# A change to a kernel

A Trainium2 kernel in raw Bass for eight cores. Each change is traced through the code before it is run; then its result is given, and at the end why.

## The inputs

From the reference program:

~~~python
D_MODEL = 2048
BATCH = 1
SEQ = 8192
DEPTH = 1
PLE_DIM = 256
CONV_A_WIDTH = 1024
CONV_A_K = 3
CONF_WIDTH = 1024
CONF_K = 31
D_FF = -(-8 * D_MODEL // (3 * 256)) * 256
EPS = 1e-6
LN_EPS = 1e-5
IN_SPLIT_SIZES = (
    CONV_A_WIDTH,
    CONV_A_WIDTH,
    CONV_A_WIDTH,
    CONF_WIDTH,
    CONF_WIDTH,
    D_MODEL,
    D_MODEL,
)
IN_COLS = sum(IN_SPLIT_SIZES)
def setup_inputs(seed: int = 0) -> dict:
    key = jax.random.key(seed)
    ks = jax.random.split(key, 24)
    f32 = jnp.float32
    L = DEPTH
    def nrm(k, shape, scale):
        return jax.random.normal(k, shape, f32) * scale
    def gain(k, shape):
        return 1.0 + 0.02 * jax.random.normal(k, shape, f32)
    return {
        "x": jax.random.normal(ks[0], (BATCH, SEQ, D_MODEL), f32),
        "p": jax.random.normal(ks[1], (DEPTH, BATCH, SEQ, PLE_DIM), f32),
        "g_mix": gain(ks[2], (L, D_MODEL)),
        "w_in": nrm(ks[3], (L, D_MODEL, IN_COLS), D_MODEL ** -0.5),
        "conv_a_w": nrm(ks[4], (L, CONV_A_K, CONV_A_WIDTH), CONV_A_K ** -0.5),
        "w_out_a": nrm(ks[5], (L, CONV_A_WIDTH, D_MODEL), CONV_A_WIDTH ** -0.5),
        "b_glu": nrm(ks[6], (L, 2 * CONF_WIDTH), 0.02),
        "conf_dw_w": nrm(ks[7], (L, CONF_K, CONF_WIDTH), CONF_K ** -0.5),
        "conf_dw_b": nrm(ks[8], (L, CONF_WIDTH), 0.02),
        "conf_ln_g": gain(ks[9], (L, CONF_WIDTH)),
        "conf_ln_b": nrm(ks[10], (L, CONF_WIDTH), 0.02),
        "w_pw_b": nrm(ks[11], (L, CONF_WIDTH, D_MODEL), CONF_WIDTH ** -0.5),
        "b_pw_b": nrm(ks[12], (L, D_MODEL), 0.02),
        "w_o": nrm(ks[13], (L, D_MODEL, D_MODEL), D_MODEL ** -0.5),
        "g_ffn": gain(ks[14], (L, D_MODEL)),
        "w_gate": nrm(ks[15], (L, D_MODEL, D_FF), D_MODEL ** -0.5),
        "w_up": nrm(ks[16], (L, D_MODEL, D_FF), D_MODEL ** -0.5),
        "w_down": nrm(ks[17], (L, D_FF, D_MODEL), D_FF ** -0.5),
        "g_ple": gain(ks[18], (L, D_MODEL)),
        "w_ple_gate": nrm(ks[19], (L, D_MODEL, D_MODEL), D_MODEL ** -0.5),
        "w_ple_proj": nrm(ks[20], (L, PLE_DIM, D_MODEL), PLE_DIM ** -0.5),
        "g_final": gain(ks[21], (D_MODEL,)),
    }
~~~

## The kernel

This version passes the check below. Parts that the changes do not touch are left out, as marked.

~~~python
import numpy as np
import concourse.bass as bass
import concourse.mybir as mybir
from concourse.bass_utils import run_bass_kernel_spmd
F32 = mybir.dt.float32
BF16 = mybir.dt.bfloat16
AF = mybir.ActivationFunctionType
ALU = mybir.AluOpType
NCORES = 8
D = 2048
SEQ = 8192
T = SEQ // NCORES
HALO = 32
TE = T + HALO
KC = D // 128
CW = 1024
NJ = CW // 128
DFF = 5632
NF = DFF // 128
PLE = 256
EPS = 1e-6
LN_EPS = 1e-5
NP = 4
TP = TE // NP
HP = HALO // NP
TQ = T // NP
SLOT = 2048
NBASE = 10
NRING = 18
BLOCKS = [4, 8, 8, 8, 8, 8]
BLK0 = [sum(BLOCKS[:b]) for b in range(len(BLOCKS))]
LASTB = len(BLOCKS) - 1
# ... lines 33 to 57 left out
PLAN = _plan()
PIDX = {nm: i for i, nm in enumerate(PLAN)}
NLOAD = len(PLAN)
NPRE = PIDX[("fg", 0)]
WTOT = NLOAD * SLOT
CBASE = {"ah": 0, "ab": 8, "ac": 16, "gv": 24, "gg": 32, "ga": 40, "gb": 56}
def _kc(w):
    k, c = w.shape
    return w.reshape(k // 128, 128, c).transpose(1, 0, 2).reshape(128, -1)
# ... lines 67 to 93 left out
P_BV, P_BG, P_CA, P_DWB, P_LNG, P_LNB, P_BPW, P_G = 0, 8, 16, 40, 72, 104, 136, 152
P_HM = P_G + 64
NPRM = P_HM + HALO
def _fm(v, n):
    return np.asarray(v, np.float32).reshape(n, 128).T
def _ph(v):
    return np.tile(np.asarray(v, np.float32).reshape(CW // 32, 32).T, (NP, 1))
def _prep_prm(conv_a_w, b_glu, conf_dw_b, conf_ln_g, conf_ln_b, b_pw_b, gains):
    prm = np.zeros((128, NPRM), np.float32)
    prm[:, P_BV:P_BV + 8] = _fm(b_glu[:CW], 8)
    prm[:, P_BG:P_BG + 8] = _fm(b_glu[CW:], 8)
    prm[:, P_CA:P_CA + 24] = conv_a_w.reshape(3, 8, 128).transpose(2, 1, 0).reshape(128, 24)
    prm[:, P_DWB:P_DWB + 32] = _ph(conf_dw_b)
    prm[:, P_LNG:P_LNG + 32] = _ph(conf_ln_g)
    prm[:, P_LNB:P_LNB + 32] = _ph(conf_ln_b)
    prm[:, P_BPW:P_BPW + 16] = _fm(b_pw_b, 16)
    for n in range(4):
        prm[:, P_G + 16 * n:P_G + 16 * n + 16] = _fm(gains[n], 16)
    return prm
DS = list(range(-8, 1))
ND = len(DS)
def _prep_taps(conf_dw_w):
    w = np.asarray(conf_dw_w, np.float32).reshape(31, CW // 32, 32)
    tab = np.zeros((NP, 32, CW // 32, ND, NP), np.float32)
    for di, d in enumerate(DS):
        for p in range(NP):
            for q in range(NP):
                k = 30 + 4 * d + p - q
                if 0 <= k <= 30:
                    tab[p, :, :, di, q] = w[k].T
    return tab.reshape(128, -1)
# ... lines 125 to 145 left out
REL = _last_uses()
def _slots():
    at, prev, holder = [], [], {}
    for i in range(NLOAD):
        if i < NPRE:
            s = i % NBASE
        else:
            q = (i - NPRE) % NRING
            s = (NPRE + q) % NBASE if q < NBASE else q
        at.append(s)
        prev.append(holder.get(s, -1 if s >= NBASE else None))
        holder[s] = i
    return at, prev
SLOT_OF, PREV = _slots()
USES = {}
for _i in range(NLOAD):
    USES[_i] = sum(1 for _q in range(_i + 1) if SLOT_OF[_q] == SLOT_OF[_i])
TG = [(0, 384), (384, 384), (768, 256)]
def build():
    nc = bass.Bass("TRN2", target_bir_lowering=False)
    x_d = nc.dram_tensor("x_ph", [128, NP, KC, TP], F32, kind="ExternalInput").ap()
    xr_d = nc.dram_tensor("x_res", [128, KC, T], F32, kind="ExternalInput").ap()
    p_d = nc.dram_tensor("p_c", [128, 2, T], F32, kind="ExternalInput").ap()
    w_d = nc.dram_tensor("wflat", [128, WTOT], F32, kind="ExternalInput").ap()
    tab_d = nc.dram_tensor("taps", [128, 32 * ND * NP], F32, kind="ExternalInput").ap()
    prm_d = nc.dram_tensor("prm", [128, NPRM], F32, kind="ExternalInput").ap()
    out_d = nc.dram_tensor("out", [128, KC, T], F32, kind="ExternalOutput").ap()
    NB4 = 53200
    big = nc.alloc_sbuf_tensor("big", [128, NB4], F32)
    def reg(off, nbytes, dt=F32):
        assert off % 4 == 0 and nbytes % 4 == 0 and (off + nbytes) <= NB4 * 4, (off, nbytes)
        v = big[:, off // 4:(off + nbytes) // 4]
        return v.bitcast(BF16) if dt == BF16 else v
    O_NT, O_YA, O_VP, O_M, O_P = 40960, 74752, 91136, 123904, 156672
    O_S = O_P + 10944
# ... lines 181 to 188 left out
    hT = reg(O_NT, 65536).rearrange("p (k t) -> p k t", k=16)
    hgA = reg(O_NT + 65536, 16384, BF16).rearrange("p (k t) -> p k t", k=8)
    hgB = reg(O_S, 16384, BF16).rearrange("p (k t) -> p k t", k=8)
    def hg(c):
        return hgA[:, c, :] if c < 8 else hgB[:, c - 8, :]
    prm = reg(O_P, NPRM * 4)
# ... lines 195 to 198 left out
    rb = reg(O_P + 6720, 4096)
# ... lines 200 to 210 left out
    NDG = len(dg)
# ... lines 212 to 240 left out
    pgs = [reg(O_S + 24576 + 2048 * i, 2048) for i in range(2)]
    psg = [reg(O_S + 28672 + 2048 * i, 2048) for i in range(2)]
    ptp = sr
    sqp = [reg(O_S + 16384 + 2048 * i, 2048) for i in range(2)]
    accp = reg(O_S + 20480, 4096)
    bank = [nc.alloc_psum_tensor(f"bank{i}", [128, 512], F32) for i in range(8)]
    sem = nc.alloc_semaphore
# ... lines 248 to 263 left out
                                                        sem("l_inv"), sem("l_nm"))
    z_mul, z_add, z_v = sem("z_mul"), sem("z_add"), sem("z_v")
    ga_dve, gb_dve = sem("ga_dve"), sem("gb_dve")
    ga_full, ga_act, ya_full, ya_dve = sem("ga_full"), sem("ga_act"), sem("ya_full"), sem("ya_dve")
    gb_full, gb_act, yb_full, yb_dve, s_m = sem("gb_full"), sem("gb_act"), sem("yb_full"), sem("yb_dve"), sem("s_m")
    o_full, o_dve, o_hg, o_sq, o_acc = sem("o_full"), sem("o_dve"), sem("o_hg"), sem("o_sq"), sem("o_acc")
    n_ss, n_std, n_inv = sem("n_ss"), sem("n_std"), sem("n_inv")
    fg_full, fg_dve, f_sl, f_sr, fu_full, fu_dve = (sem("fg_full"), sem("fg_dve"), sem("f_sl"), sem("f_sr"), sem("fu_full"),
                                                    sem("fu_dve"))
    fd_full, fd_dve, d_hg, d_sq, d_acc = sem("fd_full"), sem("fd_dve"), sem("d_hg"), sem("d_sq"), sem("d_acc")
    pg_full, pg_dve, pg_act, pp_full, pp_dve, p_h = (sem("pg_full"), sem("pg_dve"), sem("pg_act"), sem("pp_full"), sem("pp_dve"),
                                                     sem("p_h"))
    p_gn, p_sq2, y_pool = sem("p_gn"), sem("p_sq2"), sem("y_pool")
    p_sq, p_acc, y_ss, y_std, y_inv, y_out = sem("p_sq"), sem("p_acc"), sem("y_ss"), sem("y_std"), sem("y_inv"), sem("y_out")
    def loaded(nm):
        i = PIDX[nm]
        return d_w[SLOT_OF[i]], 16 * USES[i]
    def wt(nm, k):
        return slots[SLOT_OF[PIDX[nm]]].rearrange("p (k c) -> p k c", k=k)
    order = [(0, 0), (0, 1), (1, 0), (1, 1), (0, 2), (1, 2), (2, 0), (2, 1), (2, 2), (0, 3), (1, 3), (2, 3)]
    order += [(j, h) for j in range(3, NJ) for h in range(NP)]
    def nb(j, h):
        return order.index((j, h))
    def released(i):
        kind, k = PLAN[i]
# ... lines 289 to 317 left out
    def down(b):
        n = 16 // BLOCKS[b]
        if b == LASTB:
            return [(c, tt) for tt in range(2) for c in range(16)]
        return [(n * q + s, tt) for q in range(16 // n) for tt in range(2) for s in range(n)]
    def mm(e, out, pairs):
        r = None
        n = len(pairs)
        for i, (l, rh) in enumerate(pairs):
            r = e.matmul(out, lhsT=l, rhs=rh, start=(i == 0), stop=(i == n - 1))
        return r
    half = [slice(0, 512), slice(512, 1024)]
    main = slice(HP, TP)
    def xh(kc, tt):
        return xg[:, kc, 2 * tt:2 * tt + 2, main]
    def rh(tt):
        return rq[:, 2 * tt:2 * tt + 2, main]
    def v2(ap):
        return ap.rearrange("p (q t) -> p q t", q=2)
    A3 = [(slice(0, 2), main, 0, 512), (slice(2, 3), slice(HP - 1, TP), 512, TQ + 1), (slice(3, 4), slice(HP - 1, TP), 513 + TQ, TQ + 1)]
    def tensor_program(e):
        e.wait_ge(s_cst, 1)
        def gg(j, h):
            n = nb(j, h)
            if h == 0:
                e.wait_ge(*loaded(("gg", j)))
            if n >= 3:
                e.wait_ge(gg_dve, n - 2)
            w = wt(("gg", j), 16)
            for kc in range(16):
                if j == 0:
                    e.wait_ge(x_g, 16 * h + kc + 1)
                r = e.matmul(bank[n % 3][:, 0:TP], lhsT=w[:, kc, :], rhs=xg[:, kc, h, :], start=(kc == 0), stop=(kc == 15))
            r.then_inc(gg_full, 1)
        def gv(j, h):
            n = nb(j, h)
            if h == 0:
                e.wait_ge(*loaded(("gv", j)))
            if n >= 3:
                e.wait_ge(gv_dve, n - 2)
            w = wt(("gv", j), 16)
            mm(e, bank[3 + n % 3][:, 0:TP], [(w[:, kc, :], xg[:, kc, h, :]) for kc in range(16)]).then_inc(gv_full, 1)
        def xsum(h):
            e.wait_ge(x_add, 3 * h + 3)
            if h >= 2:
                e.wait_ge(x_std, h - 1)
            mm(e, bank[6 + h % 2][:, 0:TP], [(ones, xacc[h % 2][:, k, :]) for k in range(4)]).then_inc(x_ss, 1)
        def conv_b(j):
            e.wait_ge(d_up[j % 4], 256 * (j // 4 + 1))
            for g in range(4):
                i = 4 * j + g
                e.wait_ge(s_diag, i + 1)
                if j and g % 2 == 0:
                    e.wait_ge(cv_act, 4 * (j - 1) + g + 2)
                w = dg[i % NDG]
                r = mm(e, bank[6 + g // 2][:, TQ * (g % 2):TQ * (g % 2 + 1)],
                       [(w[:, di, :], up[:, j % 4, g, HP + d:HP + d + TQ]) for di, d in enumerate(DS)])
                if g % 2:
                    r.then_inc(cv_full, 1)
# ... lines 377 to 407 left out
        def sums():
            e.wait_ge(v_s1, 10)
            e.wait_ge(v_s2, 10)
            mm(e, bank[6][:, 0:TQ], [(bones, s1[:, 0:TQ])])
            mm(e, bank[7][:, 0:TQ], [(bones, s2[:, 0:TQ])]).then_inc(l_full, 1)
# ... lines 413 to 446 left out
        for c in range(KC):
# ... lines 448 to 463 left out
            for tt in range(2):
                if c:
                    e.wait_ge(gb_dve, 2 * (c - 1) + tt + 1)
                mm(e, bank[4 + tt][:, :], [(w[:, kc, :], xh(kc, tt)) for kc in range(16)]).then_inc(gb_full, 1)
            e.wait_ge(*loaded(("yb", c // 2)))
            w = wt(("yb", c // 2), 16)
# ... lines 470 to 472 left out
            for tt in range(2):
                if c:
                    e.wait_ge(yb_dve, 2 * (c - 1) + tt + 1)
                mm(e, bank[6 + tt][:, :], [(w[:, 8 * (c % 2) + k, :], vT[:, k, half[tt]]) for k in range(8)]).then_inc(yb_full, 1)
        e.wait_ge(ga_dve, 32)
        e.wait_ge(ya_dve, 32)
# ... lines 479 to 495 left out
        for b, nblock in enumerate(BLOCKS):
            for f in range(BLK0[b], BLK0[b] + nblock):
                for tt in range(2):
# ... lines 499 to 511 left out
                    if i == 0:
                        for s in range(2):
                            e.wait_ge(o_acc, 31 + s)
                            e.matmul(bank[6 + s][:, :], lhsT=ones, rhs=acco[:, half[s]], start=True, stop=True).then_inc(n_ss, 1)
                    if tt == 0:
                        e.wait_ge(*loaded(("fu", f)))
                    if i >= 2:
                        e.wait_ge(fu_dve, i - 1)
                    w = wt(("fu", f), 16)
                    mm(e, bank[2 + tt][:, :], [(w[:, kc, :], hg(kc)[:, half[tt]]) for kc in range(16)]).then_inc(fu_full, 1)
            if b == 0:
                e.wait_ge(n_std, 2)
            n = 16 // nblock
            for gi, (c, tt) in enumerate(down(b)):
# ... lines 526 to 535 left out
                   ).then_inc(fd_full, 1)
                if b == LASTB and gi == 20:
                    e.wait_ge(fg_dve, 2 * NF)
                    e.wait_ge(d_acc, 16)
                    e.matmul(bank[0][:, :], lhsT=ones, rhs=accd[:, half[0]], start=True, stop=True).then_inc(n_ss, 1)
        e.wait_ge(fd_dve, 32 * len(BLOCKS))
        g = 0
        for tg, (t0, tn) in enumerate(TG):
            ts = slice(t0, t0 + tn)
            for c in range(KC):
                if tg == 0:
                    e.wait_ge(*loaded(("pg", c)))
                if g >= 3:
                    e.wait_ge(pg_dve, g - 2)
                w = wt(("pg", c), 16)
                for kc in range(16):
                    if g == 0 and kc == 0:
                        e.wait_ge(d_hg, 16)
                    if tg == 1 and c == 0 and kc == 0:
                        e.wait_ge(d_hg, 32)
                    r = e.matmul(bank[1 + g % 3][:, 0:tn], lhsT=w[:, kc, :], rhs=hg(kc)[:, ts], start=(kc == 0), stop=(kc == 15))
                r.then_inc(pg_full, 1)
                if tg == 0 and c % 8 == 0:
                    e.wait_ge(*loaded(("pp", c // 8)))
                if g == 0:
                    e.wait_ge(d_p, 16)
                if g >= 3:
                    e.wait_ge(pp_dve, g - 2)
                w = wt(("pp", c // 8), 16)
                mm(e, bank[4 + g % 3][:, 0:tn], [(w[:, 2 * (c % 8) + k, :], pT[:, k, ts]) for k in range(2)]).then_inc(pp_full, 1)
                if g == 1:
                    e.wait_ge(d_acc, 32)
                    e.matmul(bank[7][:, :], lhsT=ones, rhs=accd[:, half[1]], start=True, stop=True).then_inc(n_ss, 1)
                if tg and c == 2:
                    q0, qn = TG[tg - 1]
                    e.wait_ge(p_acc, 16 * tg)
                    e.wait_ge(n_std, 4)
                    if tg == 2:
                        e.wait_ge(y_std, 1)
                    e.matmul(bank[0][:, 0:qn], lhsT=ones, rhs=accp[:, q0:q0 + qn], start=True, stop=True).then_inc(y_ss, 1)
                g += 1
        q0, qn = TG[2]
        e.wait_ge(p_acc, 46)
        e.matmul(bank[7][:, 0:qn], lhsT=ones, rhs=accp[:, q0:q0 + qn], start=True, stop=False)
        e.wait_ge(p_sq, 47)
        e.matmul(bank[7][:, 0:qn], lhsT=ones, rhs=sqp[0][:, 0:qn], start=False, stop=False)
        e.wait_ge(p_sq2, 1)
        e.matmul(bank[7][:, 0:qn], lhsT=ones, rhs=sqp[1][:, 0:qn], start=False, stop=True).then_inc(y_ss, 1)
    def gpsimd_program(e):
        e.dma_start(out=slots[0], in_=w_d[:, 0:SLOT]).then_inc(d_w[0], 16)
        e.memset(ones, 1.0)
        e.memset(epsr, EPS)
# ... lines 588 to 599 left out
        def load():
            i = at[0]
            at[0] = i + 1
            if PREV[i] == -1:
                e.wait_ge(o_full, 32)
            elif PREV[i] is not None:
                e.wait_ge(*released(PREV[i]))
            e.dma_start(out=slots[SLOT_OF[i]], in_=w_d[:, i * SLOT:(i + 1) * SLOT]).then_inc(d_w[SLOT_OF[i]], 16)
        def loads_after(nm):
            while at[0] < NLOAD:
                p = PREV[at[0]]
                if p == -1:
                    if REL[nm] < REL[("o", KC - 1)]:
                        return
                elif p is not None and REL[PLAN[p]] > REL[nm]:
                    return
                load()
# ... lines 617 to 630 left out
        def diag(i):
            if i >= NDG:
                q = i - NDG
                e.wait_ge(cv_full, 2 * (q // 4) + q % 4 // 2 + 1)
            e.tensor_tensor(out=dg[i % NDG].rearrange("p d (q c) -> p (d q) c", q=NP), in0=mk3,
                            in1=tab[:, i, :].unsqueeze(2).to_broadcast([128, ND * NP, 32]), op=ALU.mult).then_inc(s_diag, 1)
        e.wait_ge(s_idn, 1)
        e.wait_ge(d_tab, 16)
# ... lines 639 to 649 left out
        for j in range(NJ):
# ... lines 651 to 659 left out
            else:
                e.wait_ge(v_s1, j)
                e.tensor_tensor(out=s1, in0=s1, in1=vj, op=ALU.add).then_inc(v_s1, 1)
                e.wait_ge(v_s2, j)
                e.tensor_tensor(out=s2, in0=s2, in1=vsq[j % 2], op=ALU.add).then_inc(v_s2, 1)
        loads_after(("gv", 7))
        for i, n in ((0, 512), (1, 256)):
            e.wait_ge(v_s1, NJ + i)
            e.tensor_tensor(out=s1[:, 0:n], in0=s1[:, 0:n], in1=s1[:, n:2 * n], op=ALU.add).then_inc(v_s1, 1)
            e.wait_ge(v_s2, NJ + i)
            e.tensor_tensor(out=s2[:, 0:n], in0=s2[:, 0:n], in1=s2[:, n:2 * n], op=ALU.add).then_inc(v_s2, 1)
        def zmul(j):
            if j == 0:
                e.wait_ge(l_inv, 1)
            if j >= 2:
                e.wait_ge(z_v, 4 * (j - 1))
            e.tensor_tensor(out=zb[j % 2], in0=vpre[:, j, :, :], in1=lrs.unsqueeze(1).to_broadcast([128, 4, TQ]),
                            op=ALU.mult).then_inc(z_mul, 1)
        for j in range(NJ):
            if 3 <= j < 7:
# ... lines 680 to 682 left out
        for c in range(KC):
            for tt in range(2):
# ... lines 685 to 687 left out
                if i == 0:
                    for q in range(4):
                        e.wait_ge(d_vt[q], 512)
                    e.wait_ge(l_nm, 1)
                e.tensor_tensor(out=mT[:, c, half[tt]], in0=t1[i % 2], in1=t2[i % 2], op=ALU.add).then_inc(s_m, 1)
            loads_after(("gb", c))
        for c in range(KC):
            for tt in range(2):
                if c:
                    e.wait_ge(o_sq, 2 * c + tt + 1)
                    e.wait_ge(o_acc, 2 * (c - 1) + tt + 1)
                    e.tensor_tensor(out=acco[:, half[tt]], in0=acco[:, half[tt]], in1=sqo[tt], op=ALU.add).then_inc(o_acc, 1)
                else:
                    e.wait_ge(o_sq, tt + 1)
                    e.tensor_copy(out=acco[:, half[tt]], in_=sqo[tt]).then_inc(o_acc, 1)
            loads_after(("o", c))
        e.wait_ge(n_inv, 2)
        for b, nblock in enumerate(BLOCKS):
            for f in range(BLK0[b], BLK0[b] + nblock):
                for tt in range(2):
                    i = 2 * f + tt
                    e.wait_ge(f_sl, i + 1)
                    if i >= 2:
                        e.wait_ge(fu_dve, i - 1)
                    e.tensor_tensor(out=sr[tt], in0=sl[tt], in1=rb[:, half[tt]], op=ALU.mult).then_inc(f_sr, 1)
                loads_after(("fg", f))
            if b < LASTB:
                for q in range(nblock):
                    loads_after(("fd", (b, q)))
        for tt in range(2):
            for c in range(KC):
                i = 16 * tt + c
                e.wait_ge(d_sq, i + 1)
                if c:
                    e.wait_ge(d_acc, i)
                    e.tensor_tensor(out=accd[:, half[tt]], in0=accd[:, half[tt]], in1=sqd[i % 2], op=ALU.add).then_inc(d_acc, 1)
                else:
                    if i == 0:
                        e.wait_ge(f_sr, 2 * NF)
                    e.tensor_copy(out=accd[:, half[tt]], in_=sqd[i % 2]).then_inc(d_acc, 1)
            loads_after(("fu", NF - 1))
            if tt:
                for q in range(8):
                    loads_after(("fd", (LASTB, q)))
        assert at[0] == NLOAD, at
        def last(tg, c):
            q0, qn = TG[tg]
            hs = hT[:, c:c + 2, q0:q0 + qn]
            e.tensor_tensor(out=hs, in0=hs, in1=rb[:, q0:q0 + qn].unsqueeze(1).to_broadcast([128, 2, qn]), op=ALU.mult).then_inc(y_pool, 1)
        g = 0
        for tg, (t0, tn) in enumerate(TG):
            ts = slice(t0, t0 + tn)
            for c in range(KC if tg < 2 else KC - 2):
                e.wait_ge(p_sq, g + 1)
                if c:
                    e.wait_ge(p_acc, g)
                    e.tensor_tensor(out=accp[:, ts], in0=accp[:, ts], in1=sqp[g % 2][:, 0:tn], op=ALU.add).then_inc(p_acc, 1)
                else:
                    e.tensor_copy(out=accp[:, ts], in_=sqp[g % 2][:, 0:tn]).then_inc(p_acc, 1)
                if tg and c in (7, 9, 11):
                    if c == 7:
                        e.wait_ge(y_inv, tg)
                        e.wait_ge(p_gn, 16 * tg)
                    last(tg - 1, c + 3)
                g += 1
        e.wait_ge(y_inv, 3)
        e.wait_ge(p_gn, 48)
        last(2, 12)
        last(2, 14)
    def scalar_program(e):
        e.wait_ge(s_cst, 1)
        e.wait_ge(d_prm, 16)
        def xsquare(h, q):
            e.wait_ge(d_x[h][q], 16)
            if q == 0:
                if h >= 2:
                    e.wait_ge(x_ss, h - 1)
                out = xacc[h % 2]
            else:
                n = 3 * h + q - 1
                if n >= 2:
                    e.wait_ge(x_add, n - 1)
                out = xsq[n % 2]
            e.activation(out=out, in_=xT[:, h, 4 * q:4 * q + 4, :], func=AF.Square).then_inc(x_sq, 1)
        def table(n, func):
            e.activation(out=scr[:, n:n + 1], in_=epsr, func=func)
        def umask(j):
            e.wait_ge(gv_dve, nb(j, NP - 1) + 1)
            e.activation(out=u[:, j % 4, :, 0:HP], in_=u[:, j % 4, :, 0:HP], func=AF.Copy, scale=prm[:, P_HM:P_HM + 1]).then_inc(u_msk, 1)
        def xstd(h):
            e.wait_ge(x_ss, h + 1)
            e.activation(out=rq[:, h, :], in_=bank[6 + h % 2][:, 0:TP], func=AF.Sqrt, bias=epsr, scale=1.0 / D).then_inc(x_std, 1)
        def sig_b(j, h):
            n = nb(j, h)
            e.wait_ge(gg_dve, n + 1)
            if n >= 4:
                e.wait_ge(gv_dve, n - 3)
            e.activation(out=sg[n % 4], in_=gt[n % 2], func=AF.Sigmoid, bias=prm[:, P_BG + j:P_BG + j + 1]).then_inc(gg_act, 1)
        def evict_b(j):
            for g in range(4):
                i = 4 * j + g
                e.wait_ge(cv_full, 2 * j + g // 2 + 1)
                e.activation(out=vpre[:, j, g, :], in_=bank[6 + g // 2][:, TQ * (g % 2):TQ * (g % 2 + 1)], func=AF.Identity,
                             bias=prm[:, P_DWB + i:P_DWB + i + 1]).then_inc(cv_act, 1)
            e.wait_ge(cv_act, 4 * j + 4)
            if j >= 2:
                e.wait_ge(v_s2, j - 1)
            e.activation(out=vsq[j % 2], in_=vpre[:, j, :, :].rearrange("p g t -> p (g t)"), func=AF.Square).then_inc(v_sq, 1)
        for q in range(4):
            xsquare(0, q)
# ... lines 798 to 832 left out
        e.wait_ge(x_inv, 4)
        e.activation(out=rq2, in_=rq, func=AF.Square).then_inc(x_r2, 1)
        e.wait_ge(x_g, 64)
        for j in range(3, NJ):
# ... lines 837 to 843 left out
        def zsilu(j):
            e.wait_ge(z_add, j + 1)
            if j >= 4:
                e.wait_ge(d_vt[j % 4], 256 * (j // 4))
            for g in range(4):
                i = 4 * j + g
                e.activation(out=vq[:, j % 4, g, :], in_=zb[j % 2][:, g, :], func=AF.Silu, bias=prm[:, P_LNB + i:P_LNB + i + 1],
                             scale=prm[:, P_LNG + i:P_LNG + i + 1]).then_inc(z_v, 1)
        evict_b(7)
        e.wait_ge(l_full, 1)
        e.activation(out=lnm, in_=bank[6][:, 0:TQ], func=AF.Copy, scale=1.0 / CW).then_inc(l_mean, 1)
        e.activation(out=lvar, in_=bank[6][:, 0:TQ], func=AF.Square, scale=1.0 / CW).then_inc(l_msq, 1)
        e.wait_ge(l_var, 1)
        e.activation(out=lrs, in_=lvar, func=AF.Sqrt, bias=epsl, scale=1.0).then_inc(l_std, 1)
        for j in range(NJ):
            zsilu(j)
        for c in range(KC):
            for tt in range(2):
                i = 2 * c + tt
                e.wait_ge(ga_dve, i + 1)
                if i >= 2:
                    e.wait_ge(ya_dve, i - 1)
                e.activation(out=sga[tt], in_=tga[tt], func=AF.Sigmoid).then_inc(ga_act, 1)
            for tt in range(2):
                i = 2 * c + tt
                e.wait_ge(gb_dve, i + 1)
                if i >= 2:
                    e.wait_ge(yb_dve, i - 1)
                e.activation(out=sgb[tt], in_=tgb[tt], func=AF.Sigmoid).then_inc(gb_act, 1)
        e.wait_ge(s_m, 32)
        for c in range(KC):
            for tt in range(2):
                n = 2 * c + tt
                e.wait_ge(o_dve, n + 1)
                e.activation(out=hg(c)[:, half[tt]], in_=hT[:, c, half[tt]], func=AF.Copy,
                             scale=prm[:, P_G + 16 + c:P_G + 17 + c]).then_inc(o_hg, 1)
                if c:
                    e.wait_ge(o_acc, n - 1)
                e.activation(out=sqo[tt], in_=hT[:, c, half[tt]], func=AF.Square).then_inc(o_sq, 1)
        for s in range(2):
            e.wait_ge(n_ss, s + 1)
            e.activation(out=rb[:, half[s]], in_=bank[6 + s][:, :], func=AF.Sqrt, bias=epsr, scale=1.0 / D).then_inc(n_std, 1)
        for i in range(2 * NF):
            e.wait_ge(fg_dve, i + 1)
            if i >= 2:
                e.wait_ge(f_sr, i - 1)
            e.activation(out=sl[i % 2], in_=gs[i % 2], func=AF.Silu).then_inc(f_sl, 1)
        e.wait_ge(f_sr, 2 * NF)
        e.wait_ge(fu_full, 2 * NF)
        d0 = 32 * LASTB
        for tt in range(2):
            for c in range(KC):
                i = 16 * tt + c
                e.wait_ge(fd_dve, d0 + i + 1)
                e.activation(out=hg(c)[:, half[tt]], in_=hT[:, c, half[tt]], func=AF.Copy,
                             scale=prm[:, P_G + 32 + c:P_G + 33 + c]).then_inc(d_hg, 1)
                if i >= 2:
                    e.wait_ge(d_acc, i - 1)
                e.activation(out=sqd[i % 2], in_=hT[:, c, half[tt]], func=AF.Square).then_inc(d_sq, 1)
                if tt and c == 6:
                    e.wait_ge(n_ss, 3)
                    e.wait_ge(fu_dve, 2 * NF)
                    e.activation(out=rb[:, half[0]], in_=bank[0][:, :], func=AF.Sqrt, bias=epsr, scale=1.0 / D).then_inc(n_std, 1)
        def psquare(g, c, ts, tn):
            e.wait_ge(p_h, g + 1)
            if g >= 2:
                e.wait_ge(p_acc, g - 1)
            e.activation(out=sqp[g % 2][:, 0:tn], in_=hT[:, c, ts], func=AF.Square).then_inc(p_sq, 1)
        def pgain(g, c, ts, tn):
            if g < 47:
                e.wait_ge(p_sq, g + 1)
            else:
                e.wait_ge(p_sq2, 1)
            e.activation(out=hT[:, c, ts], in_=hT[:, c, ts], func=AF.Copy, scale=prm[:, P_G + 48 + c:P_G + 49 + c]).then_inc(p_gn, 1)
        def ystd(tg):
            q0, qn = TG[tg]
            e.wait_ge(y_ss, tg + 1)
            b = 7 if tg == 2 else 0
            e.activation(out=rb[:, q0:q0 + qn], in_=bank[b][:, 0:qn], func=AF.Sqrt, bias=epsr, scale=1.0 / D).then_inc(y_std, 1)
        groups = [(16 * tg + c, c, slice(t0, t0 + tn), tn) for tg, (t0, tn) in enumerate(TG) for c in range(KC)]
        for tg, (t0, tn) in enumerate(TG):
            for c in range(KC):
                g = 16 * tg + c
                if g == 2:
                    e.wait_ge(n_ss, 4)
                    e.activation(out=rb[:, half[1]], in_=bank[7][:, :], func=AF.Sqrt, bias=epsr, scale=1.0 / D).then_inc(n_std, 1)
                e.wait_ge(pg_dve, g + 1)
                if g >= 2:
                    e.wait_ge(pp_dve, g - 1)
                e.activation(out=psg[g % 2][:, 0:tn], in_=pgs[g % 2][:, 0:tn], func=AF.Sigmoid).then_inc(pg_act, 1)
                if g:
                    psquare(*groups[g - 1])
                if g >= 2 and g < 47:
                    pgain(*groups[g - 2])
                if tg and c == 4:
                    ystd(tg - 1)
        e.activation(out=gl[:, 0:1], in_=epsr, func=AF.Sqrt)
        for g in (45, 46, 47):
            pgain(*groups[g])
        ystd(2)
    def vector_program(e):
        e.wait_ge(s_mask, 5)
        e.tensor_copy(out=mask, in_=maskf).then_inc(s_idn, 1)
        e.wait_ge(d_prm, 16)
        def xgain(h, q):
            e.wait_ge(d_x[h][q], 16)
            for kc in range(4 * q, 4 * q + 4):
                e.tensor_scalar(out=xg[:, kc, h, :], in0=xT[:, h, kc, :], scalar1=prm[:, P_G + kc:P_G + kc + 1], scalar2=None,
                                op0=ALU.mult).then_inc(x_g, 1)
        def xadd(h, q):
            n = 3 * h + q - 1
            e.wait_ge(x_sq, 4 * h + q + 1)
            if q > 1:
                e.wait_ge(x_add, n)
            e.tensor_tensor(out=xacc[h % 2], in0=xacc[h % 2], in1=xsq[n % 2], op=ALU.add).then_inc(x_add, 1)
        def xinv(h):
            e.wait_ge(x_std, h + 1)
            e.reciprocal(out=rq[:, h, :], in_=rq[:, h, :]).then_inc(x_inv, 1)
            e.wait_ge(x_inv, h + 1)
        def gate_b(j, h):
            n = nb(j, h)
            e.wait_ge(gg_full, n + 1)
            if n >= 2:
                e.wait_ge(gg_act, n - 1)
            e.tensor_tensor(out=gt[n % 2], in0=bank[n % 3][:, 0:TP], in1=rq[:, h, :], op=ALU.mult).then_inc(gg_dve, 1)
        def glu(j, h):
            n = nb(j, h)
            e.wait_ge(gv_full, n + 1)
            pv = bank[3 + n % 3][:, 0:TP]
            e.tensor_tensor(out=pv, in0=pv, in1=rq[:, h, :], op=ALU.mult).then_inc(gv_t, 1)
            e.wait_ge(gv_t, n + 1)
            e.wait_ge(gg_act, n + 1)
            if j >= 4:
                e.wait_ge(d_up[j % 4], 256 * (j // 4))
            e.scalar_tensor_tensor(out=u[:, j % 4, h, :], in0=pv, scalar=prm[:, P_BV + j:P_BV + j + 1], in1=sg[n % 4],
                                   op0=ALU.add, op1=ALU.mult).then_inc(gv_dve, 1)
        def xpart(h, q):
            xgain(h, q)
            if q:
                xadd(h, q)
# ... lines 984 to 1024 left out
        def conv_a(j):
            taps = prm[:, P_CA + 3 * j:P_CA + 3 * j + 3]
            e.wait_ge(ac_dve, 5 * j + 5)
            e.tensor_scalar(out=c3, in0=ca[:, 0:T], scalar1=taps[:, 0:1], scalar2=None, op0=ALU.mult).then_inc(c3_tap, 1)
            for k in (1, 2):
                e.wait_ge(c3_tap, 3 * j + k)
                e.scalar_tensor_tensor(out=c3, in0=ca[:, TQ * k:TQ * k + T], scalar=taps[:, k:k + 1], in1=c3,
                                       op0=ALU.mult, op1=ALU.add).then_inc(c3_tap, 1)
            e.wait_ge(c3_tap, 3 * j + 3)
            e.wait_ge(ab_dve, 2 * j + 2)
            e.tensor_tensor(out=yaT[:, j, :], in0=c3, in1=ab, op=ALU.mult).then_inc(c3_dve, 1)
        def zadd(j):
            e.wait_ge(z_mul, j + 1)
            e.tensor_tensor(out=zb[j % 2], in0=zb[j % 2], in1=lnm.unsqueeze(1).to_broadcast([128, 4, TQ]), op=ALU.add).then_inc(z_add, 1)
# ... lines 1039 to 1041 left out
        for j in range(NJ):
# ... lines 1043 to 1067 left out
            for tt in range(2):
                e.wait_ge(ab_full, 2 * j + tt + 1)
                if j:
                    e.wait_ge(c3_dve, j)
                e.tensor_tensor(out=v2(ab[:, half[tt]]), in0=v2(bank[6 + tt][:, :]), in1=rh(tt), op=ALU.mult).then_inc(ab_dve, 1)
            conv_a(j)
            if j == 1:
# ... lines 1075 to 1077 left out
            if j == 2:
                e.wait_ge(l_std, 1)
                e.reciprocal(out=lrs, in_=lrs).then_inc(l_inv, 1)
                e.wait_ge(l_inv, 1)
                e.wait_ge(l_mean, 1)
                e.scalar_tensor_tensor(out=lnm, in0=lnm, scalar=-1.0, in1=lrs, op0=ALU.mult, op1=ALU.mult).then_inc(l_nm, 1)
                e.wait_ge(l_nm, 1)
            if 3 <= j < 7:
# ... lines 1086 to 1088 left out
        for c in range(KC):
            for tt in range(2):
                i = 2 * c + tt
                e.wait_ge(ga_full, i + 1)
                if i >= 2:
                    e.wait_ge(ga_act, i - 1)
                e.tensor_tensor(out=v2(tga[tt]), in0=v2(bank[tt][:, :]), in1=rh(tt), op=ALU.mult).then_inc(ga_dve, 1)
            for tt in range(2):
                i = 2 * c + tt
                e.wait_ge(ya_full, i + 1)
                e.wait_ge(ga_act, i + 1)
                if i >= 2:
                    e.wait_ge(s_m, i - 1)
                e.tensor_tensor(out=t1[tt], in0=bank[2 + tt][:, :], in1=sga[tt], op=ALU.mult).then_inc(ya_dve, 1)
            for tt in range(2):
                i = 2 * c + tt
                e.wait_ge(gb_full, i + 1)
                if i >= 2:
                    e.wait_ge(gb_act, i - 1)
                e.tensor_tensor(out=v2(tgb[tt]), in0=v2(bank[4 + tt][:, :]), in1=rh(tt), op=ALU.mult).then_inc(gb_dve, 1)
            for tt in range(2):
                i = 2 * c + tt
                e.wait_ge(yb_full, i + 1)
                e.wait_ge(gb_act, i + 1)
                e.scalar_tensor_tensor(out=t2[tt], in0=bank[6 + tt][:, :], scalar=prm[:, P_BPW + c:P_BPW + c + 1], in1=sgb[tt],
                                       op0=ALU.add, op1=ALU.mult).then_inc(yb_dve, 1)
        for c in range(KC):
            e.wait_ge(d_xr[c % 3], 16 * (c // 3 + 1))
            for tt in range(2):
                n = 2 * c + tt
                e.wait_ge(o_full, n + 1)
                e.tensor_tensor(out=hT[:, c, half[tt]], in0=xst[c % 3][:, half[tt]], in1=bank[n % 6][:, :], op=ALU.add).then_inc(o_dve, 1)
        for s in range(2):
            e.wait_ge(n_std, s + 1)
            e.reciprocal(out=rb[:, half[s]], in_=rb[:, half[s]]).then_inc(n_inv, 1)
        e.wait_ge(n_inv, 2)
        for b, nblock in enumerate(BLOCKS):
            for f in range(BLK0[b], BLK0[b] + nblock):
                for tt in range(2):
                    i = 2 * f + tt
                    e.wait_ge(fg_full, i + 1)
                    if i >= 2:
                        e.wait_ge(f_sl, i - 1)
                    e.tensor_tensor(out=gs[tt], in0=bank[tt][:, :], in1=rb[:, half[tt]], op=ALU.mult).then_inc(fg_dve, 1)
                    e.wait_ge(fu_full, i + 1)
                    e.wait_ge(f_sr, i + 1)
                    e.tensor_tensor(out=fT[:, f - BLK0[b], half[tt]], in0=bank[2 + tt][:, :], in1=sr[tt], op=ALU.mult).then_inc(fu_dve, 1)
            for gi, (c, tt) in enumerate(down(b)):
                g = 32 * b + gi
                hs = hT[:, c, half[tt]]
                e.wait_ge(fd_full, g + 1)
                if g == 0:
                    e.wait_ge(o_dve, 32)
                elif gi == 0:
                    e.wait_ge(fd_dve, 32 * b)
                e.tensor_tensor(out=hs, in0=hs, in1=bank[4 + g % 4][:, :], op=ALU.add).then_inc(fd_dve, 1)
                if b == LASTB and gi == 24:
                    e.wait_ge(n_std, 3)
                    e.reciprocal(out=rb[:, half[0]], in_=rb[:, half[0]]).then_inc(n_inv, 1)
        def add_ple(g, c, ts, tn):
            e.wait_ge(pp_full, g + 1)
            e.wait_ge(pg_act, g + 1)
            e.tensor_tensor(out=ptp[g % 2][:, 0:tn], in0=bank[4 + g % 3][:, 0:tn], in1=psg[g % 2][:, 0:tn], op=ALU.mult).then_inc(pp_dve, 1)
            e.wait_ge(pp_dve, g + 1)
            e.tensor_tensor(out=hT[:, c, ts], in0=hT[:, c, ts], in1=ptp[g % 2][:, 0:tn], op=ALU.add).then_inc(p_h, 1)
        def last(tg, c, n):
            q0, qn = TG[tg]
            hs = hT[:, c:c + n, q0:q0 + qn]
            e.tensor_tensor(out=hs, in0=hs, in1=rb[:, q0:q0 + qn].unsqueeze(1).to_broadcast([128, n, qn]), op=ALU.mult).then_inc(y_out, 1)
        def yinv(tg):
            q0, qn = TG[tg]
            e.wait_ge(y_std, tg + 1)
            e.reciprocal(out=rb[:, q0:q0 + qn], in_=rb[:, q0:q0 + qn]).then_inc(y_inv, 1)
            e.wait_ge(y_inv, tg + 1)
            e.wait_ge(p_gn, 16 * (tg + 1))
        e.wait_ge(n_inv, 3)
        e.wait_ge(d_sq, 32)
        g = 0
        prev = None
        for tg, (t0, tn) in enumerate(TG):
            ts = slice(t0, t0 + tn)
            for c in range(KC):
                e.wait_ge(pg_full, g + 1)
                if g >= 2:
                    e.wait_ge(pg_act, g - 1)
                e.tensor_tensor(out=pgs[g % 2][:, 0:tn], in0=bank[1 + g % 3][:, 0:tn], in1=rb[:, ts], op=ALU.mult).then_inc(pg_dve, 1)
                if prev:
                    add_ple(*prev)
                prev = (g, c, ts, tn)
                if g in (3, 6):
                    e.wait_ge(n_std, 4)
                    rp = rb[:, 512 + 256 * (g // 6):768 + 256 * (g // 6)]
                    e.reciprocal(out=rp, in_=rp).then_inc(n_inv, 1)
                    e.wait_ge(n_inv, 4 + g // 6)
                if tg and c == 5:
                    yinv(tg - 1)
                if tg and c >= 6 and c < 11:
                    last(tg - 1, 2 * (c - 6), 2)
                g += 1
        add_ple(*prev)
        g, c, ts, tn = prev
        e.wait_ge(p_h, 48)
        e.wait_ge(p_acc, 46)
        e.tensor_tensor(out=sqp[1][:, 0:tn], in0=hT[:, c, ts], in1=hT[:, c, ts], op=ALU.mult).then_inc(p_sq2, 1)
        yinv(2)
        last(2, 0, 4)
        last(2, 4, 4)
        last(2, 8, 2)
        last(2, 10, 2)
    def sync_program(e):
        e.dma_start(out=prm, in_=prm_d).then_inc(d_prm, 16)
        for h in range(NP):
            for q in range(4):
                e.dma_start(out=xT[:, h, 4 * q:4 * q + 4, :], in_=x_d[:, h, 4 * q:4 * q + 4, :]).then_inc(d_x[h][q], 16)
        e.dma_start(out=tab, in_=tab_d.rearrange("p (g e) -> p g e", g=32)).then_inc(d_tab, 16)
        e.wait_ge(x_ss, 4)
        for j in range(NJ):
            e.wait_ge(u_msk, j + 1)
            if j >= 4:
# ... lines 1208 to 1214 left out
                for g in range(4):
                    e.dma_start(out=vTq[32 * g:32 * g + 32, j, q, :], in_=vq[32 * q:32 * q + 32, j % 4, g, :]).then_inc(d_vt[j % 4], 16)
        e.wait_ge(ah_dve, 24)
        for c in range(KC):
            if c >= 3:
                e.wait_ge(o_dve, 2 * (c - 2))
            e.dma_start(out=xst[c % 3], in_=xr_d[:, c, :]).then_inc(d_xr[c % 3], 16)
        def out(c, n, tg):
            t0, tn = TG[tg]
            e.dma_start(out=out_d[:, c:c + n, t0:t0 + tn], in_=hT[:, c:c + n, t0:t0 + tn]).then_inc(d_out, 16)
        for tg in range(2):
            for c in range(0, KC, 4):
                e.wait_ge(y_out, 5 * tg + min(c // 2 + 2, 5))
                if c >= 8:
                    e.wait_ge(y_pool, 3 * tg + (1, 3)[c // 4 - 2])
                out(c, 4, tg)
        e.wait_ge(y_out, 11)
        out(0, 4, 2)
        e.wait_ge(y_pool, 7)
        out(12, 2, 2)
        e.wait_ge(y_out, 12)
        out(4, 4, 2)
        e.wait_ge(y_out, 13)
        out(8, 2, 2)
        e.wait_ge(y_pool, 8)
        out(14, 2, 2)
        e.wait_ge(y_out, 14)
        out(10, 2, 2)
        e.wait_ge(d_out, 16 * 14)
    with nc.Block() as block:
        block.tensor(tensor_program)
        block.scalar(scalar_program)
        block.vector(vector_program)
        block.gpsimd(gpsimd_program)
        block.sync(sync_program)
    return nc
_NC_CACHE = {}
def _get_nc():
    if 0 not in _NC_CACHE:
        _NC_CACHE[0] = build()
    return _NC_CACHE[0]
# ... lines 1256 to 1263 left out
    prm = _prep_prm(f(conv_a_w)[0], f(b_glu)[0], f(conf_dw_b)[0], f(conf_ln_g)[0], f(conf_ln_b)[0], f(b_pw_b)[0],
                    [f(g_mix)[0], f(g_ffn)[0], f(g_ple)[0], f(g_final)])
# ... lines 1266 to 1280 left out
def _core_out(o):
    return np.asarray(o, np.float32).reshape(128, KC, NP, TQ).transpose(3, 2, 1, 0).reshape(T, D)
def kernel(**inputs):
    in_maps = _prep_inputs(**inputs)
    nc = _get_nc()
    res = run_bass_kernel_spmd(nc, in_maps, core_ids=list(range(NCORES)))
    out = np.concatenate([_core_out(r["out"]) for r in res.results], axis=0)
    return out.reshape(1, SEQ, D)
~~~

## The check

Each version is built for the chip and then run in the instruction-level simulator with its race detector on. The run must end, and the outputs must be finite and agree with the reference within bounds. A version can fail by a data race, a semaphore race, a deadlock, NaN or inf, wrong values, a read of memory that it has not written, or a refusal by the build. The simulator fills memory that was never written with NaN and refuses most reads of bytes that still belong to an earlier tile. The race detector takes semaphore waits and drains, with what follows from them, as order. Queue order serves between TensorE's matmuls and transposes, except in the row-tile case below; on another engine it does not order a compute instruction's write after an earlier compute instruction's read, whatever the distance. It also counts as data races, when nothing orders them, two engines on one PSUM bank and 32-partition quadrant, reads included; two matmuls from different row tiles of one tiling mode into one bank and quadrant; and two Pool instructions in which different Q7 cores both read or both write the same 16 partitions, the cores being counted from each operand's start partition. A wait on an engine's compute instruction covers its earlier compute instructions. Most reads of SBUF or PSUM bytes last written under another tensor's name are refused, padding included.

## Change 1, to the kernel above

~~~diff
--- before.py
+++ after.py
@@ -273,7 +273,7 @@
     fd_full, fd_dve, d_hg, d_sq, d_acc = sem("fd_full"), sem("fd_dve"), sem("d_hg"), sem("d_sq"), sem("d_acc")
     pg_full, pg_dve, pg_act, pp_full, pp_dve, p_h = (sem("pg_full"), sem("pg_dve"), sem("pg_act"), sem("pp_full"), sem("pp_dve"),
                                                      sem("p_h"))
-    p_gn, p_sq2, y_pool = sem("p_gn"), sem("p_sq2"), sem("y_pool")
+    p_gn, p_sq2, p_hn, y_pool, y_cp = sem("p_gn"), sem("p_sq2"), sem("p_hn"), sem("y_pool"), sem("y_cp")
     p_sq, p_acc, y_ss, y_std, y_inv, y_out = sem("p_sq"), sem("p_acc"), sem("y_ss"), sem("y_std"), sem("y_inv"), sem("y_out")
     def loaded(nm):
         i = PIDX[nm]
@@ -545,7 +545,9 @@
             for c in range(KC):
                 if tg == 0:
                     e.wait_ge(*loaded(("pg", c)))
-                if g >= 3:
+                if g >= 35:
+                    e.wait_ge(pg_act, g - 2)
+                elif g >= 3:
                     e.wait_ge(pg_dve, g - 2)
                 w = wt(("pg", c), 16)
                 for kc in range(16):
@@ -553,6 +555,8 @@
                         e.wait_ge(d_hg, 16)
                     if tg == 1 and c == 0 and kc == 0:
                         e.wait_ge(d_hg, 32)
+                    if tg == 2 and c == 0:
+                        e.wait_ge(p_hn, kc + 1)
                     r = e.matmul(bank[1 + g % 3][:, 0:tn], lhsT=w[:, kc, :], rhs=hg(kc)[:, ts], start=(kc == 0), stop=(kc == 15))
                 r.then_inc(pg_full, 1)
                 if tg == 0 and c % 8 == 0:
@@ -560,7 +564,7 @@
                 if g == 0:
                     e.wait_ge(d_p, 16)
                 if g >= 3:
-                    e.wait_ge(pp_dve, g - 2)
+                    e.wait_ge(p_h, g - 2)
                 w = wt(("pp", c // 8), 16)
                 mm(e, bank[4 + g % 3][:, 0:tn], [(w[:, 2 * (c % 8) + k, :], pT[:, k, ts]) for k in range(2)]).then_inc(pp_full, 1)
                 if g == 1:
@@ -730,10 +734,6 @@
                 for q in range(8):
                     loads_after(("fd", (LASTB, q)))
         assert at[0] == NLOAD, at
-        def last(tg, c):
-            q0, qn = TG[tg]
-            hs = hT[:, c:c + 2, q0:q0 + qn]
-            e.tensor_tensor(out=hs, in0=hs, in1=rb[:, q0:q0 + qn].unsqueeze(1).to_broadcast([128, 2, qn]), op=ALU.mult).then_inc(y_pool, 1)
         g = 0
         for tg, (t0, tn) in enumerate(TG):
             ts = slice(t0, t0 + tn)
@@ -744,16 +744,13 @@
                     e.tensor_tensor(out=accp[:, ts], in0=accp[:, ts], in1=sqp[g % 2][:, 0:tn], op=ALU.add).then_inc(p_acc, 1)
                 else:
                     e.tensor_copy(out=accp[:, ts], in_=sqp[g % 2][:, 0:tn]).then_inc(p_acc, 1)
-                if tg and c in (7, 9, 11):
-                    if c == 7:
-                        e.wait_ge(y_inv, tg)
-                        e.wait_ge(p_gn, 16 * tg)
-                    last(tg - 1, c + 3)
                 g += 1
-        e.wait_ge(y_inv, 3)
+        q0, qn = TG[2]
+        e.wait_ge(y_cp, 1)
         e.wait_ge(p_gn, 48)
-        last(2, 12)
-        last(2, 14)
+        for c in (12, 14):
+            hs = hT[:, c:c + 2, q0:q0 + qn]
+            e.tensor_tensor(out=hs, in0=hs, in1=rb[:, q0:q0 + qn].unsqueeze(1).to_broadcast([128, 2, qn]), op=ALU.mult).then_inc(y_pool, 1)
     def scalar_program(e):
         e.wait_ge(s_cst, 1)
         e.wait_ge(d_prm, 16)
@@ -895,7 +892,8 @@
             for c in range(KC):
                 i = 16 * tt + c
                 e.wait_ge(fd_dve, d0 + i + 1)
-                e.activation(out=hg(c)[:, half[tt]], in_=hT[:, c, half[tt]], func=AF.Copy,
+                gt_ = slice(512 * tt, TG[2][0]) if tt else half[0]
+                e.activation(out=hg(c)[:, gt_], in_=hT[:, c, gt_], func=AF.Copy,
                              scale=prm[:, P_G + 32 + c:P_G + 33 + c]).then_inc(d_hg, 1)
                 if i >= 2:
                     e.wait_ge(d_acc, i - 1)
@@ -927,10 +925,14 @@
                 if g == 2:
                     e.wait_ge(n_ss, 4)
                     e.activation(out=rb[:, half[1]], in_=bank[7][:, :], func=AF.Sqrt, bias=epsr, scale=1.0 / D).then_inc(n_std, 1)
-                e.wait_ge(pg_dve, g + 1)
                 if g >= 2:
                     e.wait_ge(pp_dve, g - 1)
-                e.activation(out=psg[g % 2][:, 0:tn], in_=pgs[g % 2][:, 0:tn], func=AF.Sigmoid).then_inc(pg_act, 1)
+                if tg < 2:
+                    e.wait_ge(pg_dve, g + 1)
+                    e.activation(out=psg[g % 2][:, 0:tn], in_=pgs[g % 2][:, 0:tn], func=AF.Sigmoid).then_inc(pg_act, 1)
+                else:
+                    e.wait_ge(pg_full, g + 1)
+                    e.activation(out=psg[g % 2][:, 0:tn], in_=bank[1 + g % 3][:, 0:tn], func=AF.Sigmoid).then_inc(pg_act, 1)
                 if g:
                     psquare(*groups[g - 1])
                 if g >= 2 and g < 47:
@@ -941,6 +943,9 @@
         for g in (45, 46, 47):
             pgain(*groups[g])
         ystd(2)
+        q0, qn = TG[2]
+        e.wait_ge(y_inv, 3)
+        e.activation(out=rb[:, q0:q0 + qn], in_=bank[7][:, 0:qn], func=AF.Copy, scale=1.0).then_inc(y_cp, 1)
     def vector_program(e):
         e.wait_ge(s_mask, 5)
         e.tensor_copy(out=mask, in_=maskf).then_inc(s_idn, 1)
@@ -1146,21 +1151,28 @@
                     e.wait_ge(n_std, 3)
                     e.reciprocal(out=rb[:, half[0]], in_=rb[:, half[0]]).then_inc(n_inv, 1)
         def add_ple(g, c, ts, tn):
+            pp = bank[4 + g % 3][:, 0:tn]
             e.wait_ge(pp_full, g + 1)
             e.wait_ge(pg_act, g + 1)
-            e.tensor_tensor(out=ptp[g % 2][:, 0:tn], in0=bank[4 + g % 3][:, 0:tn], in1=psg[g % 2][:, 0:tn], op=ALU.mult).then_inc(pp_dve, 1)
+            e.tensor_tensor(out=pp, in0=pp, in1=psg[g % 2][:, 0:tn], op=ALU.mult).then_inc(pp_dve, 1)
             e.wait_ge(pp_dve, g + 1)
-            e.tensor_tensor(out=hT[:, c, ts], in0=hT[:, c, ts], in1=ptp[g % 2][:, 0:tn], op=ALU.add).then_inc(p_h, 1)
+            e.tensor_tensor(out=hT[:, c, ts], in0=hT[:, c, ts], in1=pp, op=ALU.add).then_inc(p_h, 1)
+        def ybank(tg):
+            return bank[7 if tg == 2 else 0]
         def last(tg, c, n):
             q0, qn = TG[tg]
             hs = hT[:, c:c + n, q0:q0 + qn]
-            e.tensor_tensor(out=hs, in0=hs, in1=rb[:, q0:q0 + qn].unsqueeze(1).to_broadcast([128, n, qn]), op=ALU.mult).then_inc(y_out, 1)
+            e.tensor_tensor(out=hs, in0=hs, in1=ybank(tg)[:, 0:qn].unsqueeze(1).to_broadcast([128, n, qn]), op=ALU.mult).then_inc(y_out, 1)
         def yinv(tg):
             q0, qn = TG[tg]
             e.wait_ge(y_std, tg + 1)
-            e.reciprocal(out=rb[:, q0:q0 + qn], in_=rb[:, q0:q0 + qn]).then_inc(y_inv, 1)
+            e.reciprocal(out=ybank(tg)[:, 0:qn], in_=rb[:, q0:q0 + qn]).then_inc(y_inv, 1)
             e.wait_ge(y_inv, tg + 1)
             e.wait_ge(p_gn, 16 * (tg + 1))
+        def hnorm(c):
+            t0, tn = TG[2]
+            e.scalar_tensor_tensor(out=hg(c)[:, t0:t0 + tn], in0=hT[:, c, t0:t0 + tn], scalar=prm[:, P_G + 32 + c:P_G + 33 + c],
+                                   in1=rb[:, t0:t0 + tn], op0=ALU.mult, op1=ALU.mult).then_inc(p_hn, 1)
         e.wait_ge(n_inv, 3)
         e.wait_ge(d_sq, 32)
         g = 0
@@ -1168,10 +1180,16 @@
         for tg, (t0, tn) in enumerate(TG):
             ts = slice(t0, t0 + tn)
             for c in range(KC):
-                e.wait_ge(pg_full, g + 1)
-                if g >= 2:
-                    e.wait_ge(pg_act, g - 1)
-                e.tensor_tensor(out=pgs[g % 2][:, 0:tn], in0=bank[1 + g % 3][:, 0:tn], in1=rb[:, ts], op=ALU.mult).then_inc(pg_dve, 1)
+                if tg < 2:
+                    e.wait_ge(pg_full, g + 1)
+                    if g >= 2:
+                        e.wait_ge(pg_act, g - 1)
+                    e.tensor_tensor(out=pgs[g % 2][:, 0:tn], in0=bank[1 + g % 3][:, 0:tn], in1=rb[:, ts], op=ALU.mult).then_inc(pg_dve, 1)
+                if 8 <= g < 16:
+                    hnorm(g - 8)
+                if 16 <= g < 20:
+                    hnorm(2 * g - 24)
+                    hnorm(2 * g - 23)
                 if prev:
                     add_ple(*prev)
                 prev = (g, c, ts, tn)
@@ -1182,7 +1200,7 @@
                     e.wait_ge(n_inv, 4 + g // 6)
                 if tg and c == 5:
                     yinv(tg - 1)
-                if tg and c >= 6 and c < 11:
+                if tg and c >= 6 and c < 14:
                     last(tg - 1, 2 * (c - 6), 2)
                 g += 1
         add_ple(*prev)
@@ -1224,21 +1242,19 @@
             e.dma_start(out=out_d[:, c:c + n, t0:t0 + tn], in_=hT[:, c:c + n, t0:t0 + tn]).then_inc(d_out, 16)
         for tg in range(2):
             for c in range(0, KC, 4):
-                e.wait_ge(y_out, 5 * tg + min(c // 2 + 2, 5))
-                if c >= 8:
-                    e.wait_ge(y_pool, 3 * tg + (1, 3)[c // 4 - 2])
+                e.wait_ge(y_out, 8 * tg + c // 2 + 2)
                 out(c, 4, tg)
-        e.wait_ge(y_out, 11)
+        e.wait_ge(y_out, 17)
         out(0, 4, 2)
-        e.wait_ge(y_pool, 7)
+        e.wait_ge(y_out, 18)
+        out(4, 4, 2)
+        e.wait_ge(y_pool, 1)
         out(12, 2, 2)
-        e.wait_ge(y_out, 12)
-        out(4, 4, 2)
-        e.wait_ge(y_out, 13)
+        e.wait_ge(y_out, 19)
         out(8, 2, 2)
-        e.wait_ge(y_pool, 8)
+        e.wait_ge(y_pool, 2)
         out(14, 2, 2)
-        e.wait_ge(y_out, 14)
+        e.wait_ge(y_out, 20)
         out(10, 2, 2)
         e.wait_ge(d_out, 16 * 14)
     with nc.Block() as block:
~~~

### Trace

1. Hunks in diff order.
 - Semaphores `p_hn` and `y_cp` are added.
 - TensorE: gate-bank wait becomes `pg_act` from g=35; hg reads at g=32 wait on `p_hn`; the pp bank wait becomes `p_h`.
 - GpSimd: `last` is removed from the loop; the tail waits on `y_cp` and scales hT chunks 12-15 from rb.
 - ScalarE: the tt=1 hg copy shrinks to 512:768; third-group sigmoids read banks 1-3; a final Copy moves bank 7 to rb[768:1024].
 - VectorE: `add_ple` works in place in banks 4-6; `yinv` writes bank 0 or 7; `last` reads that bank; `hnorm` writes hg[768:1024]; the pgs multiply is dropped for tg=2; the `last` range grows to c<14.
 - Sync: output waits use new `y_out` and `y_pool` counts.

2. Gate banks, `bank[1 + g % 3]`. pg_dve now ends at 32 (g=0..31). PE at g=32, 33, 34 waits for pg_dve 30, 31, 32, all reachable, and these cover the Vector reads at g=29, 30, 31. At g=35 it waits for pg_act 33, the sigmoid of g=32 from bank 3, which g=35 overwrites. At g=47, pg_act 45 covers g=44. The ScalarE reads follow `e.wait_ge(pg_full, g + 1)`. Each bank keeps one user at a time; closed.

3. Who writes hg[768:1024] before PE reads it at g=32? hnorm(0..7) runs at g=8..15, and g=16 gives c=8,9, through g=19 with c=14,15: sixteen increments. PE waits for `p_hn` at kc+1, so 1..16, before each kc of c=0; later c follow on the same queue. TG[1] ends at 768, within the shortened ScalarE copy, whose 32 `d_hg` increments remain.

4. Does hnorm use a finished rb and an unmodified hT? At g=6 the slice is `768 + 0` to 1024 and Vector waits n_inv 5; n_inv counts 2, 3, 4, 5. hnorm starts at g=8. hT columns 768:1024 change only in add_ple of g>=32, after hnorm ends. Earlier hT writes are covered: Vector waits `d_sq` 32, and each square waited for its fd_dve. Old PE reads of hg are covered by the Vector waits on fu_full up to 88, and old ScalarE writes come before those reads through the o_hg waits. The operands are SBUF fp32 with one SBUF pointer scalar and a bf16 SBUF output, all at partition 0. Legal and ordered.

5. In-place pp. `out=pp, in0=pp, in1=psg` has one PSUM tensor input and an fp32 PSUM output; the add then has hT in SBUF and pp in PSUM. The Trainium skill's PSUM page limits a Vector instruction to one PSUM tensor input, and that is kept. The multiply and add are separated by `e.wait_ge(pp_dve, g + 1)`. PE overwrites bank 4+g%3 after `p_h` g-2, meaning add_ple(g-3) is complete: g=3 waits 1, g=47 waits 45. psg reuse waits pp_dve g-1, which is add_ple(g-2). Closed.

6. Could the new waits lock up in group 2? PE g=36 needs pg_act 34 and p_h 34. ScalarE g=33 needs pg_full 34 and pp_dve 32. Vector reaches add_ple(33) in iteration 34, needing pg_act 34 and pp_full 34. All are earlier groups. Vector iteration 37 first runs add_ple(36), then yinv(1), needing y_std 2 from ScalarE g=36 and p_gn 32 from ScalarE g=33. y_ss 2 comes from PE g=34 after p_acc 32. No cycle.

7. Bank 0. For tg=0, PE writes it at g=18 after n_std 4, ScalarE reads it, Vector `yinv(0)` at g=21 waits y_std 1 and writes it, and last(0) reads at g=22..29. PE rewrites it at g=34. The explicit y_std 1 wait does not cover last(0). However, PE waited p_h 32 for its pp matmul at g=34; add_ple(31) is issued in iteration 32, after the last read at g=29, and a wait on an engine's compute instruction covers its earlier compute instructions. For tg=1, the sequence is y_ss 2, y_std 2, yinv(1), then last(1) at g=38..45, with no further writer. Closed.

8. Bank 7 at the end. PE finishes y_ss 3. ScalarE `ystd(2)` reads bank 7 into rb and raises y_std 3. Vector `yinv(2)` waits y_std 3 and writes `ybank(2)[:, 0:256]`, raising y_inv 3. Up to here the bank passes in order.

9. After y_inv 3, who holds bank 7? ScalarE runs `e.wait_ge(y_inv, 3)` followed by `activation(out=rb[:, q0:q0 + qn], in_=bank[7][:, 0:qn], func=AF.Copy...)`, raising y_cp. Vector, inside yinv(2), runs `e.wait_ge(y_inv, tg + 1)`, that is 3, then `p_gn` 48, and goes on to last(2, 0, 4), whose in1 is `ybank(2)[:, 0:256]`, again bank 7, all 128 partitions.

10. Is there a line ordering the two readers? p_gn 48 is raised by `pgain` of g=47, which ScalarE issues before `ystd(2)`; it is already covered by y_std 3 and says nothing about the Copy. The only wait on `y_cp` is GpSimd's. The four last(2, ...) calls have no wait between them, and ScalarE waits for no `y_out`. So the ScalarE read and the Vector reads of bank 7 are released by the same increment and are unordered. The PSUM page says ScalarE-read with VectorE-read on one bank and quadrant collides too, and the check counts reads. This is a PSUM bank conflict.

11. Remaining places. GpSimd reads rb, not PSUM, after y_cp 1, and hT chunks 12-15 after p_gn 48. The Copy rewrites rb[768:1024] after y_inv 3, so the reciprocal's read is done. The sync counts are y_out 8, 16, then 17..20, y_pool 1 and 2, and 14 output DMAs: eight plus six. All agree.

12. The values are consistent: hnorm applies gain and inverse norm before the gate matmul, as the product after it did. One fault stands: ScalarE's final Copy and Vector's last(2, ...) on bank 7, both enabled by y_inv 3, with no order on any schedule. The forecast is that the race detector reports a PSUM bank conflict at the tail.

Verdict before the run: it fails with a data race (chance of passing: 4 in 100).

### Result

The version failed with a data race.

~~~text
PsumBankConflict: PSUM bank conflict (core 0): DVE READ(bank7) and the earlier Activation READ(bank7) both use PSUM bank 7, partitions 0-31, and nothing orders them: the earlier instruction is Activation instruction #576 and engine DVE is only synchronized with Activation instructions through #575.
Prior Instruction I-12295 : ACT Activation out=[dt.float32@big_set+41616:[[53200, 128], [1, 256]]] in=[dt.float32@bank7_set:[[512, 128], [1, 256]], 0, 1, 0] func=ActivationFunctionType.Copy  update:S[y_cp]++1
Current Instruction I-14826 : DVE TensorTensor out=[dt.float32@big_set+11008:[[53200, 128], [1024, 4], [1, 256]]] in=[dt.float32@big_set+11008:[[53200, 128], [1024, 4], [1, 256]], dt.float32@bank7_set:[[512, 128], [0, 4], [1, 256]]] op=AluOpType.mult  update:S[y_out]++1
~~~

## Trying a fix

Steps 9 and 10 found this: ACT's `y_cp` Copy (#576) and DVE's `last(2, 0, 4)` both read bank7. DVE is synchronized only through #575, likely `ystd(2)`. Vector must wait for `y_cp` 1 after `yinv(2)`; that one wait covers all four `last(2, ...)` calls.

~~~diff
--- before.py
+++ after.py
@@ -1210,4 +1210,5 @@
         e.tensor_tensor(out=sqp[1][:, 0:tn], in0=hT[:, c, ts], in1=hT[:, c, ts], op=ALU.mult).then_inc(p_sq2, 1)
         yinv(2)
+        e.wait_ge(y_cp, 1)
         last(2, 0, 4)
         last(2, 4, 4)
~~~

The Copy needs only `y_inv` 3, which Vector raises inside `yinv(2)` before the new wait, so no cycle forms. All four tail reads then follow the Copy, and no later instruction touches bank 7. Bank 0 passes in order, through `p_h` 32 and `y_std`. The output counts are unchanged. The remaining risk is a race in the new `hnorm` or `pp` paths that the first report hid; the printed waits appear to cover both. Chance of passing: 93 in 100.

The patched version passed the check.

The run confirms that one `e.wait_ge(y_cp, 1)` before `last(2, 0, 4)` cures the reported race and that the check finds no second fault behind it; the patched version was not run on a chip. All of change 1 stays. Given up is the overlap of the `Copy` with Vector's first final multiply: reads of one bank and quadrant by two engines have to take turns.

## Why change 1 failed

The deciding rule, in the check and in the Trainium skill's PSUM page, is that two engines on one bank and quadrant conflict, reads included. Before change 1 this reciprocal stayed in `rb`, in SBUF, where the final multiplies of Vector and GpSimd read it, so the rule did not apply. The output of a run on a chip could be wrong: the PSUM page measured this kind of read pair raising `PSUM_COLLISION`, mostly with wrong data.

The trace in hindsight. The forecast was right. Steps 8 to 10 decided it, and step 10 named the reported pair: both readers are "released by the same increment".

Step 4 is false in "change only in add_ple of g>=32": `pgain` for g=32 to 47 and the final multiplies also write hT columns 768:1024. All come later than hnorm, so its closure holds. That step's "through the o_hg waits" rests on left-out lines, since no printed TensorE line waits on o_hg.

Step 12 is loose in "as the product after it did": the old product into `pgs` applied only the inverse norm, and the gain was already in the ScalarE copy into hg. The values still agree.

The passing run supports the closures of steps 2, 3 and 5 to 7, whose lines stand in the patched version. For bank 0 it bears out step 7's order through p_h 32, with no further wait.

To carry over. When an inverse or other result is moved into a PSUM bank, list every engine that reads or writes that bank, and check that some wait orders every two accesses by different engines to one quadrant of it, two reads included, since one shared release orders neither.
